# A change to a kernel

A Trainium2 kernel in Tile. Each change is traced through the code before it is run; then its result is given, and at the end why.

## The reference

~~~python
import jax, jax.numpy as jnp
from jax import lax
import numpy as np
D_MODEL = 1024
BATCH = 1
SEQ = 256
DEPTH = 2
CHUNK = 64
N_META = 16
CONV_WIDTH = 31
POOL_WINDOWS = (2, 4, 8, 16)
N_POOL_GROUPS = len(POOL_WINDOWS)
POOL_GROUP = D_MODEL // N_POOL_GROUPS
D_FF = 2816
N_EXPERTS = 8
TOP_K = 2
D_FF_EXPERT = 3584
N_MIX_A = (DEPTH + 1) // 2
N_MIX_B = DEPTH // 2
N_DENSE = (DEPTH + 1) // 2
N_MOE = DEPTH // 2
RMS_EPS = 1e-6
LN_EPS = 1e-5
kernel_name = "hybrid_conv_pool_moe_encoder"
def rms_norm(x, g):
    xf = x.astype(jnp.float32)
    y = xf * lax.rsqrt(jnp.mean(xf * xf, axis=-1, keepdims=True) + RMS_EPS)
    return y.astype(x.dtype) * g
def layer_norm(x, g, b):
    xf = x.astype(jnp.float32)
    mu = jnp.mean(xf, axis=-1, keepdims=True)
    var = jnp.mean(jnp.square(xf - mu), axis=-1, keepdims=True)
    y = (xf - mu) * lax.rsqrt(var + LN_EPS)
    return y.astype(x.dtype) * g + b
def conformer_conv(h, w_pw1, b_pw1, w_dw, b_dw, ln_g, ln_b, w_pw2, b_pw2):
    u = h @ w_pw1 + b_pw1
    a, gate = jnp.split(u, 2, axis=-1)
    u = a * jax.nn.sigmoid(gate)
    u = lax.conv_general_dilated(
        u, w_dw[:, None, :].astype(u.dtype),
        window_strides=(1,), padding=((CONV_WIDTH - 1, 0),),
        dimension_numbers=("NWC", "WIO", "NWC"),
        feature_group_count=D_MODEL) + b_dw
    u = jax.nn.silu(layer_norm(u, ln_g, ln_b))
    return u @ w_pw2 + b_pw2
def multiscale_pool(h, w_group, scale):
    B, L, _ = h.shape
    hg = h.reshape(B, L, N_POOL_GROUPS, POOL_GROUP).astype(jnp.float32)
    pos = jnp.arange(L)
    outs = []
    for gi, w in enumerate(POOL_WINDOWS):
        xg = hg[:, :, gi, :]
        cs = jnp.cumsum(xg, axis=1)
        cs_shift = jnp.pad(cs, ((0, 0), (w, 0), (0, 0)))[:, :L]
        count = jnp.minimum(pos + 1, w).astype(jnp.float32)[None, :, None]
        outs.append((cs - cs_shift) / count - xg)
    pooled = jnp.stack(outs, axis=2).astype(h.dtype)
    mixed = jnp.einsum("blgc,gcd->blgd", pooled, w_group)
    return mixed.reshape(B, L, D_MODEL) * scale
def swiglu(h, w_gate, w_up, w_down):
    return (jax.nn.silu(h @ w_gate) * (h @ w_up)) @ w_down
def moe_swiglu(h, w_router, e_gate, e_up, e_down):
    logits = (h @ w_router).astype(jnp.float32)
    top_vals, top_idx = lax.top_k(logits, TOP_K)
    top_w = jax.nn.softmax(top_vals, axis=-1)
    combine = jnp.sum(jax.nn.one_hot(top_idx, N_EXPERTS, dtype=jnp.float32)
                      * top_w[..., None], axis=-2).astype(h.dtype)
    y = jnp.zeros_like(h)
    for e in range(N_EXPERTS):
        y = y + combine[..., e:e + 1] * swiglu(h, e_gate[e], e_up[e], e_down[e])
    return y
def setup_inputs(seed: int = 0) -> dict:
    key = jax.random.key(seed)
    ks = iter(jax.random.split(key, 32))
    D = D_MODEL
    def nrm(shape, fan_in):
        return jax.random.normal(next(ks), shape, jnp.float32) * (fan_in ** -0.5)
    def gain(shape):
        return 1.0 + 0.05 * jax.random.normal(next(ks), shape, jnp.float32)
    def bias(shape):
        return 0.02 * jax.random.normal(next(ks), shape, jnp.float32)
    return {
        "x": jax.random.normal(next(ks), (BATCH, SEQ, D), jnp.float32),
        "meta_tokens": jax.random.normal(next(ks), (N_META, D), jnp.float32),
        "conv_w_pw1": nrm((N_MIX_A, D, 2 * D), D),
        "conv_b_pw1": bias((N_MIX_A, 2 * D)),
        "conv_w_dw": nrm((N_MIX_A, CONV_WIDTH, D), CONV_WIDTH),
        "conv_b_dw": bias((N_MIX_A, D)),
        "conv_ln_g": gain((N_MIX_A, D)),
        "conv_ln_b": bias((N_MIX_A, D)),
        "conv_w_pw2": nrm((N_MIX_A, D, D), D),
        "conv_b_pw2": bias((N_MIX_A, D)),
        "pool_w_group": nrm((N_MIX_B, N_POOL_GROUPS, POOL_GROUP, POOL_GROUP), POOL_GROUP),
        "pool_scale": gain((N_MIX_B, D)),
        "ffn_w_gate": nrm((N_DENSE, D, D_FF), D),
        "ffn_w_up": nrm((N_DENSE, D, D_FF), D),
        "ffn_w_down": nrm((N_DENSE, D_FF, D), D_FF),
        "moe_w_router": nrm((N_MOE, D, N_EXPERTS), D),
        "moe_w_gate": nrm((N_MOE, N_EXPERTS, D, D_FF_EXPERT), D),
        "moe_w_up": nrm((N_MOE, N_EXPERTS, D, D_FF_EXPERT), D),
        "moe_w_down": nrm((N_MOE, N_EXPERTS, D_FF_EXPERT, D), D_FF_EXPERT),
        "mix_norm_g": gain((DEPTH, D)),
        "ffn_norm_g": gain((DEPTH, D)),
        "final_norm_g": gain((D,)),
    }
def reference(x, meta_tokens,
              conv_w_pw1, conv_b_pw1, conv_w_dw, conv_b_dw, conv_ln_g, conv_ln_b,
              conv_w_pw2, conv_b_pw2,
              pool_w_group, pool_scale,
              ffn_w_gate, ffn_w_up, ffn_w_down,
              moe_w_router, moe_w_gate, moe_w_up, moe_w_down,
              mix_norm_g, ffn_norm_g, final_norm_g):
    B = x.shape[0]
    meta = jnp.broadcast_to(meta_tokens[None].astype(x.dtype), (B, N_META, D_MODEL))
    h = jnp.concatenate([meta, x], axis=1)
    for i in range(DEPTH):
        j = i // 2
        hn = rms_norm(h, mix_norm_g[i])
        if i % 2 == 0:
            h = h + conformer_conv(hn, conv_w_pw1[j], conv_b_pw1[j], conv_w_dw[j],
                                   conv_b_dw[j], conv_ln_g[j], conv_ln_b[j],
                                   conv_w_pw2[j], conv_b_pw2[j])
        else:
            h = h + multiscale_pool(hn, pool_w_group[j], pool_scale[j])
        hn = rms_norm(h, ffn_norm_g[i])
        if i % 2 == 0:
            h = h + swiglu(hn, ffn_w_gate[j], ffn_w_up[j], ffn_w_down[j])
        else:
            h = h + moe_swiglu(hn, moe_w_router[j], moe_w_gate[j], moe_w_up[j], moe_w_down[j])
    h = h[:, N_META:]
    return rms_norm(h, final_norm_g)
_drawn_inputs = setup_inputs
def setup_inputs(seed=0):
    import zlib
    import numpy as np
    out = dict(_drawn_inputs(seed))
    spreads = {}
    factors = {'conv_ln_b': 3.159}
    for name, (base, spread) in spreads.items():
        noise = np.random.default_rng([zlib.crc32(name.encode()), seed]).standard_normal(out[name].shape)
        drawn = base * np.exp(spread * noise) if base else spread * noise
        out[name] = __import__('jax').numpy.asarray(drawn.astype(out[name].dtype))
    for name, factor in factors.items():
        out[name] = (out[name] * factor).astype(out[name].dtype)
    return out
~~~

## The kernel

This version passes the check below. Parts that the changes do not touch are left out, as marked.

~~~python
import numpy as np
import concourse.bass as bass
import concourse.tile as tile
from concourse import mybir
F32 = mybir.dt.float32
F32R = mybir.dt.float32r
I32 = mybir.dt.int32
U32 = mybir.dt.uint32
AF = mybir.ActivationFunctionType
OP = mybir.AluOpType
PSUM = bass.MemoryType.PSUM
D = 1024
SEQ = 256
META = 16
T = SEQ + META
KC = D // 128
TAPS = 31
DFF = 2816
FC = DFF // 128
FH = FC // 2
NE = 8
DFE = 3584
FT = DFE // 512
WINDOWS = (2, 4, 8, 16)
RMS_EPS = 1e-6
LN_EPS = 1e-5
RAW, RAW_BUFS = 2048, 9
UNIT, W_BUFS = 1024, 6
PE_TAPS = ((4, 7), (5, TAPS), (6, TAPS), (7, TAPS))
DG = 8
ABOUT = 5
SECOND_AT = (4, 1)
POOL_AFTER = (2, 4, 6, 7)
COLS = {}
# ... lines 35 to 40 left out
NSMALL = _o
class Weights:
    def __init__(self, nc, raw_pool, hi_pool, lo_pool, tiles):
        self.nc, self.raw_pool, self.hi_pool, self.lo_pool = nc, raw_pool, hi_pool, lo_pool
        self.tiles, self.units = tiles, []
        for i, (_, sizes) in enumerate(tiles):
            s = 0
            for n in sizes:
                self.units.append((i, s, n))
                s += n
        self.raw, self.done, self.ahead = {}, {}, W_BUFS
        self.loaded = self.n_hi = self.n_lo = self.used = self.freed = 0
    def load(self, parts=False):
        if self.loaded == len(self.tiles):
            return
        src, sizes = self.tiles[self.loaded]
        t = self.raw_pool.tile([128, RAW], F32, name="raw")
        s = 0
        for n in sizes if parts else [sum(sizes)]:
            self.nc.sync.dma_start(t[:, s:s + n], src[:, s:s + n])
            s += n
        self.raw[self.loaded] = t
        self.loaded += 1
    def hi(self, upto=None):
        end = min(self.freed + self.ahead, len(self.units))
        while self.n_hi < (end if upto is None else min(end, upto)):
            i, s, n = self.units[self.n_hi]
            hi = self.hi_pool.tile([128, UNIT], F32R, name="w_hi")
            lo = self.lo_pool.tile([128, UNIT], F32R, name="w_lo")
            self.nc.scalar.copy(hi[:, :n], self.raw[i][:, s:s + n])
            self.done[self.n_hi] = (hi[:, :n], lo[:, :n])
            self.n_hi += 1
    def lo(self):
        while self.n_lo < self.n_hi:
            i, s, n = self.units[self.n_lo]
            hi, lo = self.done[self.n_lo]
            self.nc.vector.tensor_sub(lo, self.raw[i][:, s:s + n], hi.bitcast(F32))
            self.n_lo += 1
            if self.n_lo == len(self.units) or self.units[self.n_lo][0] != i:
                del self.raw[i]
                self.load()
    def next(self):
        self.used += 1
        assert self.used <= self.n_lo
        return self.done.pop(self.used - 1)
    def release(self, n=1):
        self.freed += n
        self.hi()
def body(tc, xT, w_pw1, w_pw2, w_gu, w_dn, w_pool, m_gate, m_up, m_down, small, final_g, out):
    from contextlib import ExitStack
    nc = tc.nc
    PE, ACT, DVE, POOL = nc.tensor, nc.scalar, nc.vector, nc.gpsimd
    ctx = ExitStack()
    def pool(stack, name, bufs=1, **kw):
        return stack.enter_context(tc.tile_pool(name=name, bufs=bufs, reuse_waits="tile", **kw))
    ctx.enter_context(tc.manual_schedule())
    consts = pool(ctx, "consts")
# ... lines 98 to 100 left out
    sm = consts.tile([128, NSMALL], F32)
    nc.scalar.dma_start(sm, small)
    def col(name, i):
        return sm[:, COLS[name]][:, i:i + 1]
# ... lines 105 to 108 left out
    tmp = pool(dense, "tmp", 2, side="right")
    h = hp.tile([128, KC, T], F32, name="h")
# ... lines 111 to 125 left out
    def moe_tile(w, i):
        e, f = steps[i]
        for p in range(2):
            tiles.append((w[e, f, p], [1024, 1024]))
# ... lines 130 to 135 left out
    W = Weights(nc, raw_pool, hi_pool, lo_pool, tiles)
    for i in range(RAW_BUFS):
        W.load(parts=i < 2)
    diff = consts.tile([128, SEQ], F32)
    POOL.iota(diff, pattern=[[1, SEQ]], base=0, channel_multiplier=-1,
              allow_small_or_imprecise_dtypes=True)
    diff_m = consts.tile([META, META], F32)
    POOL.iota(diff_m, pattern=[[1, META]], base=META, channel_multiplier=-1,
              allow_small_or_imprecise_dtypes=True)
    slots = consts.tile([128, 128], F32)
    POOL.iota(slots, pattern=[[1, 128]], base=0, channel_multiplier=0,
              allow_small_or_imprecise_dtypes=True)
    mean = consts.tile([128, 128], F32)
    DVE.memset(mean, 1.0 / D)
    avg = consts.tile([128, 128], F32)
    DVE.memset(avg, 1.0 / 128)
    neg_avg = consts.tile([128, 128], F32)
    DVE.memset(neg_avg, -1.0 / 128)
    ones = consts.tile([128, 128], F32)
    DVE.memset(ones, 1.0)
    eps = consts.tile([128, 2], F32)
    DVE.memset(eps[:, 0:1], RMS_EPS)
    DVE.memset(eps[:, 1:2], LN_EPS)
    ident = consts.tile([128, 128], F32)
    DVE.tensor_scalar(ident, diff[:, :128], 0.0, None, op0=OP.is_equal)
    before = consts.tile([128, 128], F32)
    DVE.tensor_scalar(before, diff[:, :128], 0.0, None, op0=OP.is_gt)
    wr = consts.tile([128, KC, NE], F32)
    spare = consts.tile([128, 1], F32)
    def table(func):
        ACT.activation(spare, eps[:, 0:1], func)
    def rsqrt(dst, ms, e, scratch, n, p=128):
        ev = RMS_EPS if e == 0 else LN_EPS
        s = scratch.tile([p, n], F32, name="rs_s", bufs=1)
        ACT.activation(s, ms, AF.Sqrt, bias=eps[:p, e:e + 1])
        r0 = scratch.tile([p, n], F32, name="rs_r", bufs=1)
        DVE.reciprocal(r0, s)
        t1 = scratch.tile([p, n], F32, name="rs_t", bufs=1)
        DVE.scalar_tensor_tensor(t1, r0, -0.5, r0, op0=OP.mult, op1=OP.mult)
        DVE.scalar_tensor_tensor(t1, ms, ev, t1, op0=OP.add, op1=OP.mult)
        DVE.scalar_tensor_tensor(dst, t1, 1.5, r0, op0=OP.add, op1=OP.mult)
    def mm3(ps, w, x, first, last):
        PE.matmul(ps, lhsT=w[0], rhs=x[0], start=first, stop=False)
        PE.matmul(ps, lhsT=w[0], rhs=x[1], start=False, stop=False)
        PE.matmul(ps, lhsT=w[1], rhs=x[0], start=False, stop=last)
    xh = act.tile([128, KC, T], F32R, name="xh")
    xl = act.tile([128, KC, T], F32R, name="xl")
    rstd = act.tile([128, T], F32, name="rstd")
    ssq = act.tile([128, T], F32, name="ssq")
    def split(hi, lo, src):
        ACT.copy(hi, src)
        DVE.tensor_sub(lo, src, hi.bitcast(F32))
    def scaled_hi(k, src, g):
        ACT.activation(xh[:, k], src, AF.Copy, scale=g)
    def scaled_lo(k, src, g):
        DVE.scalar_tensor_tensor(xl[:, k], src, g, xh[:, k].bitcast(F32), op0=OP.mult,
                                 op1=OP.subtract)
    def blocks(w, n):
        return [t.rearrange("p (k m) -> p k m", k=n) for t in w]
    def column(psum, behind, x=(xh, xl)):
        ps = psum.tile([128, T], F32, name="mm")
        wh, wl = blocks(W.next(), KC)
        for k in range(KC):
            mm3(ps, (wh[:, k], wl[:, k]), (x[0][:, k], x[1][:, k]), k == 0, k == KC - 1)
        W.release()
        behind(ps)
        W.lo()
    def square(src, **kw):
        sq = tmp.tile([128, T], F32, name="sq", bufs=3)
        ACT.activation(sq, src, AF.Square, **kw)
        return sq
    def add_square(total, m, src):
        if m == 0:
            ACT.activation(total, src, AF.Square)
        else:
            DVE.tensor_add(total, total, square(src))
    def add_mean(ps, n, x):
        PE.matmul(ps, lhsT=mean, rhs=x, start=(n == 0), stop=(n == KC - 1))
    with ExitStack() as cs:
# ... lines 215 to 217 left out
        psum = pool(cs, "cps", 5, space=PSUM)
        pstat = pool(cs, "cst", 1, space=PSUM)
        u = cv.tile([128, KC, TAPS - 1 + T], F32, name="u")
        v = cv.tile([128, KC, T], F32, name="v")
# ... lines 222 to 229 left out
        ms = pstat.tile([128, T], F32, name="ms")
# ... lines 231 to 253 left out
        def build_diags():
            if not pe_taps:
                return
            group = pe_taps.pop(0)
            t = dg_pool.tile([128, DG, 128], F32, name="dg")
            for i, (c, j) in enumerate(group):
                ACT.activation(t[:, i], ident, AF.Copy, scale=col("w_dw", c * TAPS + j))
            diags.append((group, t))
        sig = {}
        def glu_gate(c, ps):
            if c == 0:
                W.lo()
                for k in range(KC):
                    add_mean(ms, k, v[:, k])
                rsqrt(rstd, ms, 0, tmp, T)
            a = tmp.tile([128, T], F32, name="hn")
            DVE.tensor_mul(a, ps, rstd)
            sig[c] = tmp.tile([128, T], F32, name="sig")
            ACT.activation(sig[c], a, AF.Sigmoid, bias=col("b_pw1", KC + c))
        def glu(c, ps):
            b = tmp.tile([128, T], F32, name="hn")
            DVE.tensor_mul(b, ps, rstd)
            DVE.scalar_tensor_tensor(u[:, c, TAPS - 1:], b, col("b_pw1", c), sig.pop(c), op0=OP.add,
                                     op1=OP.mult)
# ... lines 278 to 287 left out
        mu = pstat.tile([128, T], F32, name="mu")
        msq = pstat.tile([128, T], F32, name="ms")
        z0 = cv.tile([128, T], F32, name="z0")
        z = lambda c: z0 if c == ABOUT else v[:, c]
        cm, n_sum, shifted = [], [0], []
        def shift():
            while cm and done:
                c = done.pop(0)
                DVE.tensor_sub(z(c), v[:, c], cm[0])
                shifted.append((c, square(z(c))))
        def sums():
            while shifted:
                c, sq = shifted.pop(0)
                add_mean(msq, n_sum[0], sq)
                add_mean(mu, n_sum[0], z(c))
                n_sum[0] += 1
        pc = {}
        while diags:
            group, t = diags.pop(0)
            for i, (c, j) in enumerate(group):
                if j == 0:
                    pc[c] = psum.tile([128, T], F32, name="mm")
# ... lines 310 to 323 left out
            if ABOUT in done and not cm:
                cm.append(pstat.tile([128, T], F32, name="cm"))
# ... lines 326 to 337 left out
        sh = sx.tile([128, KC, T], F32R, name="sh")
        slo = sx.tile([128, KC, T], F32R, name="slo")
        d2 = tmp.tile([128, T], F32, name="hn")
        ACT.activation(d2, mu, AF.Square)
        var = tmp.tile([128, T], F32, name="sig")
# ... lines 343 to 345 left out
        dr = cv.tile([128, T], F32, name="dr")
        DVE.tensor_mul(dr, mu, rstd)
        s = None
        for k in range(KC + 1):
            prev = s
            if k < KC:
                n = tmp.tile([128, T], F32, name="hn")
                DVE.tensor_mul(n, z(k), rstd)
                DVE.tensor_sub(n, n, dr)
                s = tmp.tile([128, T], F32, name="sig")
# ... lines 356 to 358 left out
        def mixed(m, ps):
            DVE.scalar_tensor_tensor(h[:, m], ps, col("b_pw2", m), h[:, m], op0=OP.add, op1=OP.add)
            scaled_hi(m, h[:, m], col("ffn_g0", m))
            scaled_lo(m, h[:, m], col("ffn_g0", m))
            add_square(ssq, m, h[:, m])
        ws = [blocks(W.next(), KC) for _ in range(4)]
        ps4 = [psum.tile([128, T], F32, name="mm") for _ in range(4)]
# ... lines 366 to 378 left out
    h3 = h[:, :, META:]
    toks = ((0, META, 128), (1, META + 128, 128), (2, 0, META))
    po = pool(dense, "po", side="right")
    y_t = po.tile([128, 2, D], F32, name="y_t")
    y_m = po.tile([META, D], F32, name="y_m")
    band = po.tile([128, 4, SEQ], F32R, name="band")
    band_m = po.tile([META, 4, META], F32R, name="band_m")
    def make_band(dst, diff, n, scratch):
        c0 = scratch.tile([n[0], n[1]], F32, name="b0", bufs=1)
        eq = scratch.tile([n[0], n[1]], F32, name="b1", bufs=1)
        DVE.tensor_scalar(eq, diff, 0.0, None, op0=OP.is_equal)
        for i, w in enumerate(WINDOWS):
            DVE.tensor_scalar(c0, diff, 0.0, 1.0 / w, op0=OP.is_ge, op1=OP.mult)
            DVE.scalar_tensor_tensor(c0, diff, float(w), c0, op0=OP.is_lt, op1=OP.mult)
            DVE.tensor_sub(dst[:, i], c0, eq)
    with ExitStack() as cs:
        ff = pool(cs, "ff", side="right")
        psum = pool(cs, "fps", 3, space=PSUM)
        pstat = pool(cs, "fst", 1, space=PSUM)
        ppool = pool(cs, "fpt", 2, space=PSUM)
        gh = ff.tile([128, FH, T], F32R, name="gh")
        gl = ff.tile([128, FH, T], F32R, name="gl")
        ms = pstat.tile([128, T], F32, name="ms")
        sl = {}
        def gate(s, f, ps):
            if s == 0 and f == 0:
                PE.matmul(ms, lhsT=mean, rhs=ssq, start=True, stop=True)
                rsqrt(rstd, ms, 0, tmp, T)
            a = tmp.tile([128, T], F32, name="hn")
            DVE.tensor_mul(a, ps, rstd)
            sl[f] = tmp.tile([128, T], F32, name="sig")
            ACT.activation(sl[f], a, AF.Silu)
        def up(f, ps):
            b = tmp.tile([128, T], F32, name="hn")
            DVE.tensor_mul(b, ps, rstd)
            DVE.tensor_mul(b, b, sl.pop(f))
            split(gh[:, f], gl[:, f], b)
        st = pstat.tile([128, 3], F32, name="st")
        def pool_sums():
            for b, t0, n in toks:
                PE.matmul(st[:n, b:b + 1], lhsT=ssq[:, t0:t0 + n], rhs=mean[:, 0:1], start=True,
                          stop=True)
        def pool_products(g):
            wh, wl = blocks(W.next(), 2)
            pt = ppool.tile([128, 2, 256], F32, name="pt")
            pm = ppool.tile([META, 256], F32, name="pm", bufs=1)
            for b, t0, n in toks:
                ps = pm if b == 2 else pt[:, b]
                for c in range(2):
                    k = 2 * g + c
                    x = (xh[:, k, t0:t0 + n], xl[:, k, t0:t0 + n])
                    mm3(ps, x, (wh[:, c], wl[:, c]), c == 0, c == 1)
            W.release()
            d = slice(g * 256, g * 256 + 256)
            ACT.copy(y_t[:, :, d], pt)
            ACT.copy(y_m[:, d], pm)
            W.lo()
        for s in range(2):
# ... lines 437 to 447 left out
            for m in range(KC):
                ps = psum.tile([128, T], F32, name="mm")
                for k0, n in ((0, 6), (6, 5)):
                    wh, wl = blocks(W.next(), n)
                    for k in range(n):
                        mm3(ps, (wh[:, k], wl[:, k]), (gh[:, k0 + k], gl[:, k0 + k]),
                            k0 + k == 0, k0 + k == FH - 1)
                    W.release()
                    if k0 == 0:
                        W.lo()
                DVE.tensor_add(h[:, m], ps, h[:, m])
                if s == 1:
                    g = col("mix_g1", m)
                    scaled_hi(m, h[:, m], g)
                    scaled_lo(m, h[:, m], g)
                    add_square(ssq, m, h[:, m])
                W.lo()
                if s == 1 and m in POOL_AFTER[:-1]:
                    pool_products(POOL_AFTER.index(m))
        pool_products(3)
        pool_sums()
        rst = po.tile([128, 3], F32, name="rst")
        for p, c in ((128, slice(0, 2)), (META, slice(2, 3))):
            rsqrt(rst[:p, c], st[:p, c], 0, ff, c.stop - c.start, p)
    res = pool(ctx, "res")
    xth = res.tile([128, 2, D], F32R, name="xth")
    xtl = res.tile([128, 2, D], F32R, name="xtl")
    rc = res.tile([128, 2, NE, 2], F32, name="rc")
    posm = res.tile([128, 2, NE], F32, name="posm")
    cnt_i = res.tile([128, 1], I32, name="cnt_i")
    rt = pool(ctx, "rt")
    with ExitStack() as cs:
        yp = pool(cs, "yp", side="right")
        psum = pool(cs, "pps", 2, space=PSUM)
        ptr = pool(cs, "ptr", 4, space=PSUM)
        pacc = pool(cs, "pacc", 1, space=PSUM)
        yh, yl = (t.rearrange("p k t -> p (k t)")[:, :2 * D].rearrange("p (b d) -> p b d", b=2)
                  for t in (xh, xl))
        ymh = yp.tile([META, D], F32R, name="ymh")
        yml = yp.tile([META, D], F32R, name="yml")
        lgT = pacc.tile([NE, SEQ], F32, name="lgT")
        tr = {}
        def weigh(d):
            d = slice(d * 512, d * 512 + 512)
            for hi, lo, src, r in ((yh[:, 0, d], yl[:, 0, d], y_t[:, 0, d], rst[:, 0:1]),
                                   (yh[:, 1, d], yl[:, 1, d], y_t[:, 1, d], rst[:, 1:2]),
                                   (ymh[:, d], yml[:, d], y_m[:, d], rst[:META, 2:3])):
                ACT.activation(hi, src, AF.Copy, scale=r)
                DVE.scalar_tensor_tensor(lo, src, r, hi.bitcast(F32), op0=OP.mult, op1=OP.subtract)
        def window(m):
            d = slice(m * 128, m * 128 + 128)
            g = m // 2
            ps = psum.tile([128, SEQ], F32, name="po")
            PE.matmul(ps, lhsT=yh[:, 0, d], rhs=band[:, g], start=True, stop=False)
            PE.matmul(ps, lhsT=yl[:, 0, d], rhs=band[:, g], start=False, stop=False)
            PE.matmul(ps[:, 128:], lhsT=yh[:, 1, d], rhs=band[:, g, :128], start=False, stop=False)
            PE.matmul(ps[:, 128:], lhsT=yl[:, 1, d], rhs=band[:, g, :128], start=False, stop=False)
            PE.matmul(ps[:, :META], lhsT=ymh[:, d], rhs=band_m[:, g], start=False, stop=False)
            PE.matmul(ps[:, :META], lhsT=yml[:, d], rhs=band_m[:, g], start=False, stop=True)
            DVE.scalar_tensor_tensor(h3[:, m], ps, col("pool_scale", m), h3[:, m],
                                     op0=OP.mult, op1=OP.add)
        def to_tokens(m):
            PE.matmul(lgT, lhsT=wr[:, m], rhs=h3[:, m], start=(m == 0), stop=(m == KC - 1))
            for t in range(2):
                if m % 4 == 0:
                    tr[t] = ptr.tile([128, 512], F32, name="tr")
                PE.transpose(tr[t][:, m % 4 * 128:(m % 4 + 1) * 128],
                             h3[:, m, t * 128:(t + 1) * 128], ident)
        def token_split(half):
            s = slice(half * 512, half * 512 + 512)
            for t in range(2):
                split(xth[:, t, s], xtl[:, t, s], tr[t])
        def token_squares(half):
            for t in range(2):
                ACT.activation(tr[t], tr[t], AF.Square, accum_out=sq4[:, half, t:t + 1])
        sq4 = rt.tile([128, 2, 2], F32, name="sq4")
        weigh(0)
        for m in range(KC + 1):
            if m == 2:
                weigh(1)
            if m < KC:
                window(m)
            if m:
                to_tokens(m - 1)
            if m == 4:
                token_split(0)
                token_squares(0)
        lgs = rt.tile([NE, SEQ], F32, name="lgs")
        DVE.tensor_copy(lgs, lgT)
        pl = psum.tile([128, 2, NE], F32, name="po")
        for t in range(2):
            PE.transpose(pl[:, t], lgs[:, t * 128:(t + 1) * 128], ident[:NE, :NE])
        lg = rt.tile([128, 2, NE], F32, name="lg")
        DVE.tensor_copy(lg, pl)
        m8 = rt.tile([128, 2, 8], F32, name="m8")
        ix = rt.tile([128, 2, 8], U32, name="ix")
        ixf = rt.tile([128, 2, 8], F32, name="ixf")
        for t in range(2):
            DVE.max(m8[:, t], lg[:, t])
            DVE.max_index(ix[:, t], m8[:, t], lg[:, t])
        DVE.tensor_copy(ixf, ix)
        oh = rt.tile([128, 2, 2, NE], F32, name="oh")
        sel = rt.tile([128, 2, NE], F32, name="sel")
        for t in range(2):
            for r in range(2):
                DVE.tensor_scalar(oh[:, t, r], slots[:, :NE], ixf[:, t, r:r + 1], None,
                                  op0=OP.is_equal)
        DVE.tensor_add(sel, oh[:, :, 0], oh[:, :, 1])
        pp = psum.tile([128, 3, NE], F32, name="po")
        PE.matmul(pp[:, 0], lhsT=before, rhs=sel[:, 0], start=True, stop=True)
        PE.matmul(pp[:, 1], lhsT=before, rhs=sel[:, 1], start=True, stop=False)
        PE.matmul(pp[:, 1], lhsT=ones, rhs=sel[:, 0], start=False, stop=True)
        PE.matmul(pp[:, 2], lhsT=ones, rhs=sel[:, 0], start=True, stop=False)
        PE.matmul(pp[:, 2], lhsT=ones, rhs=sel[:, 1], start=False, stop=True)
        token_split(1)
        DVE.scalar_tensor_tensor(posm, pp[:, 0:2], 1.0, sel, op0=OP.add, op1=OP.mult)
        DVE.tensor_scalar(posm, posm, -1.0, None, op0=OP.add)
        token_squares(1)
        mst = rt.tile([128, 2], F32, name="mst")
        mxc = rt.tile([128, 1], F32, name="mxc")
        DVE.reduce_max(mxc, pp[:, 2], axis=mybir.AxisListType.X)
        DVE.tensor_copy(cnt_i, mxc)
    def factors_of_tokens():
        DVE.tensor_add(mst, sq4[:, 0], sq4[:, 1])
        DVE.tensor_scalar(mst, mst, 1.0 / D, None, op0=OP.mult)
        rst = rt.tile([128, 2], F32, name="rst3")
        rsqrt(rst, mst, 0, rt, 2)
        dl = rt.tile([128, 2], F32, name="dl")
        DVE.tensor_sub(dl, m8[:, :, 1], m8[:, :, 0])
        DVE.tensor_mul(dl, dl, rst)
        ex = rt.tile([128, 2], F32, name="ex")
        ACT.activation(ex, dl, AF.Exp)
        den = rt.tile([128, 2], F32, name="den")
        DVE.tensor_scalar(den, ex, 1.0, None, op0=OP.add)
        wt = rt.tile([128, 2, 2], F32, name="wt")
        DVE.reciprocal(wt[:, :, 0], den)
        DVE.tensor_mul(wt[:, :, 1], wt[:, :, 0], ex)
        for t in range(2):
            DVE.tensor_scalar(rc[:, t, :, 0], oh[:, t, 0], wt[:, t, 0:1], None, op0=OP.mult)
            DVE.scalar_tensor_tensor(rc[:, t, :, 0], oh[:, t, 1], wt[:, t, 1:2], rc[:, t, :, 0],
                                     op0=OP.mult, op1=OP.add)
            DVE.tensor_copy(rc[:, t, :, 1], rst[:, t:t + 1].to_broadcast([128, NE]))
        table(AF.Silu)
# ... lines 591 to 593 left out
    yacc = acc.tile([128, 2, D], F32, name="yacc")
    grow = acc.tile([128, D], F32, name="grow")
    nc.scalar.dma_start(grow, bass.AP(tensor=final_g.tensor, offset=final_g.offset,
                                      ap=[[0, 128], [1, D]]))
    def assign(P, e, base):
        for t in range(2):
            if base:
                DVE.tensor_scalar(P[:, t], slots, float(base), posm[:, t, e:e + 1], op0=OP.add,
                                  op1=OP.is_equal)
            else:
                DVE.tensor_scalar(P[:, t], slots, posm[:, t, e:e + 1], None, op0=OP.is_equal)
    def gather(e, pm, tiles, base):
        P, xgh, xgl, PT, cr = tiles
        def features(kk):
            ps = pm.tile([128, 512], F32, name="m")
# ... lines 609 to 622 left out
        def factors():
            ps = pm.tile([128, 512], F32, name="m")
            for t in range(2):
                PE.transpose(ps[:, t * 128:(t + 1) * 128], P[:, t].bitcast(F32), ident)
            for t in range(2):
                PE.matmul(ps[:, 256:258], lhsT=P[:, t].bitcast(F32), rhs=rc[:, t, e],
                          start=(t == 0), stop=(t == 1))
            ACT.copy(PT, ps[:, :256])
            DVE.tensor_copy(cr, ps[:, 256:258])
        return ([lambda: assign(P, e, base)]
                + [lambda kk=kk: features(kk) for kk in range(0, KC, 2)] + [factors])
    def scatter(py, PT, cr, pm, ws):
        yh = ws.tile([128, D], F32R, name="yh", bufs=1)
        yl = ws.tile([128, D], F32R, name="yl", bufs=1)
        def weigh(s):
            ACT.activation(yh[:, s], py[:, s], AF.Copy, scale=cr[:, 0:1])
            DVE.scalar_tensor_tensor(yl[:, s], py[:, s], cr[:, 0:1], yh[:, s].bitcast(F32),
                                     op0=OP.mult, op1=OP.subtract)
        def add(t, s):
            ps = pm.tile([128, 512], F32, name="m")
            PE.matmul(ps, lhsT=PT[:, t * 128:(t + 1) * 128], rhs=yh[:, s], start=True, stop=False)
            PE.matmul(ps, lhsT=PT[:, t * 128:(t + 1) * 128], rhs=yl[:, s], start=False, stop=True)
            DVE.tensor_add(yacc[:, t, s], ps, yacc[:, t, s])
        ss = [slice(0, 512), slice(512, 1024)]
        return ([lambda s=s: weigh(s) for s in ss] + [lambda: None]
                + [lambda t=t, s=s: add(t, s) for t in range(2) for s in ss])
    with ExitStack() as cs:
# ... lines 650 to 653 left out
        pm = pool(cs, "mpm", 2, space=PSUM)
        experts, side = {}, []
        def beside():
            W.release()
            if side:
                side.pop(0)()
            W.lo()
        def expert_tiles():
            return (ws.tile([128, 2, 128], F32R, name="P"),
                    ws.tile([128, KC, 128], F32R, name="xgh"),
                    ws.tile([128, KC, 128], F32R, name="xgl"),
                    ws.tile([128, 256], F32R, name="PT"), ws.tile([128, 2], F32, name="cr"))
        def flip_tiles():
            return (ws.tile([128, 512], F32R, name="hh"), ws.tile([128, 512], F32R, name="hl"))
        spares = {}
        def start_expert(e):
            tiles = spares.pop("expert", None) or expert_tiles()
            experts[e] = tiles[1:]
            return gather(e, pm, tiles, 0)
        def project(ps, e, mid=None):
            xgh, xgl = experts[e][:2]
            for k in range(KC):
                if k % 2 == 0:
                    wh, wl = blocks(W.next(), 2)
                if k == 4 and mid:
                    mid()
                PE.matmul(ps, lhsT=xgh[:, k], rhs=wh[:, k % 2], start=(k == 0), stop=False)
                PE.matmul(ps, lhsT=xgl[:, k], rhs=wh[:, k % 2], start=False, stop=False)
                PE.matmul(ps, lhsT=xgh[:, k], rhs=wl[:, k % 2], start=False, stop=(k == KC - 1))
                if k % 2 and k < KC - 1:
                    beside()
        def flip(h_t, tiles=None):
            ps = pm.tile([128, 512], F32, name="m")
            for j in range(4):
                PE.transpose(ps[:, j * 128:(j + 1) * 128], h_t[:, j * 128:(j + 1) * 128], ident)
            hh, hl = tiles or flip_tiles()
            split(hh, hl, ps)
            return hh, hl
        def down(py, hh, hl, f, half_done=None):
            for i in range(8):
                s, j = divmod(i, 4)
# ... lines 695 to 706 left out
        def second_groups():
# ... lines 708 to 712 left out
            sl = ws.tile([128, 512], F32, name="sl")
            with tc.If(count > 128), ExitStack() as cs:
                wp = pool(cs, "ow", 1)
                ht = wp.tile([128, 512], F32, name="ht", bufs=1)
                def products(ps, xs, src, first=True, last=True):
                    w = wp.tile([128, 512], F32, name="w", bufs=2)
                    nc.sync.dma_start(w, src)
                    for i, x in enumerate(xs):
                        PE.matmul(ps, lhsT=x.bitcast(F32), rhs=w, start=first and i == 0,
                                  stop=last and i == len(xs) - 1)
                for e in range(NE):
                    for piece in gather(e, pm, tiles, 128):
                        piece()
                    py = py_pool.tile([128, D], F32, name="py")
                    for f in range(FT):
                        pg = pg_pool.tile([128, 512], F32, name="pg")
                        pu = pu_pool.tile([128, 512], F32, name="pu")
# ... lines 730 to 745 left out
        pieces = start_expert(0)
        for piece in pieces[:-1]:
            piece()
        factors_of_tokens()
        pieces[-1]()
# ... lines 751 to 755 left out
        for e, f in steps:
            if (e, f) == steps[-1]:
                W.ahead = 3
            pg = pg_pool.tile([128, 512], F32, name="pg")
# ... lines 760 to 762 left out
            sl = ws.tile([128, 512], F32, name="sl")
# ... lines 764 to 766 left out
            pu = pu_pool.tile([128, 512], F32, name="pu")
            project(pu, e)
            ht = ws.tile([128, 512], F32, name="ht")
# ... lines 770 to 774 left out
            if prev:
# ... lines 776 to 780 left out
                if pf == 0:
                    py = py_pool.tile([128, D], F32, name="py")
# ... lines 783 to 789 left out
        pieces = scatter(py, *experts.pop(NE - 1)[2:], pm, ws)
        sq = ws.tile([128, 2, 2], F32, name="sq", bufs=1)
        r = ws.tile([128, 2], F32, name="r", bufs=1)
        o = [ws.tile([128, D], F32, name="o", tag="xgh") for _ in range(2)]
        def half_done(s):
            pieces[s]()
            c = slice(s * 512, s * 512 + 512)
            for t in range(2):
                pieces[3 + 2 * t + s]()
                ACT.activation(o[t][:, c], yacc[:, t, c], AF.Square, accum_out=sq[:, s, t:t + 1])
# ... lines 800 to 832 left out
    wr = i["moe_w_router"][0].reshape(KC, 128, NE).transpose(1, 0, 2).reshape(128, KC * NE)
    parts = {"b_pw1": chunks(i["conv_b_pw1"][0]), "w_dw": dw, "b_dw": chunks(i["conv_b_dw"][0]),
             "ln_g": chunks(i["conv_ln_g"][0]), "ln_b": chunks(i["conv_ln_b"][0]),
             "b_pw2": chunks(i["conv_b_pw2"][0]), "mix_g0": chunks(i["mix_norm_g"][0]),
             "mix_g1": chunks(i["mix_norm_g"][1]), "ffn_g0": chunks(i["ffn_norm_g"][0]),
             "ffn_g1": chunks(i["ffn_norm_g"][1]), "pool_scale": chunks(i["pool_scale"][0]),
             "w_router": wr}
# ... lines 840 to 842 left out
def kernel(**inputs):
    import concourse.bacc as bacc
    from concourse.bass_utils import run_bass_kernel_spmd
    nc = bacc.Bacc("TRN2", target_bir_lowering=False, num_devices=1)
    arrays = layout({n: np.asarray(v) for n, v in inputs.items()})
    aps = {n: nc.dram_tensor(n, a.shape, mybir.dt.from_np(a.dtype), kind="ExternalInput").ap()
           for n, a in arrays.items()}
    out = nc.dram_tensor("out_0", (SEQ, D), F32, kind="ExternalOutput").ap()
    with tile.TileContext(nc) as tc:
        body(tc, out=out, **aps)
    r = run_bass_kernel_spmd(nc, [arrays], core_ids=[0])
    return r.results[0]["out_0"].reshape(1, SEQ, D)
~~~

## The check

Each version is built for the chip and then run in the instruction-level simulator with its race detector on. The run must end, and the outputs must be finite and agree with the reference within bounds. A version can fail by a data race, a semaphore race, a deadlock, NaN or inf, wrong values, a read of memory that it has not written, or a refusal by the build. The simulator fills memory that was never written with NaN and refuses most reads of bytes that still belong to an earlier tile. Tile gives a tile its slot at its first write; tiles of one tag take their slots in the order in which the code first writes them, while other ready work may be reordered; a deadlock over slots is found when the kernel is built.

## Change 1, to the kernel above

~~~diff
--- before.py
+++ after.py
@@ -4,6 +4,7 @@
 from concourse import mybir
 F32 = mybir.dt.float32
 F32R = mybir.dt.float32r
+BF16 = mybir.dt.bfloat16
 I32 = mybir.dt.int32
 U32 = mybir.dt.uint32
 AF = mybir.ActivationFunctionType
@@ -143,7 +144,7 @@
     POOL.iota(diff_m, pattern=[[1, META]], base=META, channel_multiplier=-1,
               allow_small_or_imprecise_dtypes=True)
     slots = consts.tile([128, 128], F32)
-    POOL.iota(slots, pattern=[[1, 128]], base=0, channel_multiplier=0,
+    POOL.iota(slots, pattern=[[1, 128]], base=1, channel_multiplier=0,
               allow_small_or_imprecise_dtypes=True)
     mean = consts.tile([128, 128], F32)
     DVE.memset(mean, 1.0 / D)
@@ -151,15 +152,15 @@
     DVE.memset(avg, 1.0 / 128)
     neg_avg = consts.tile([128, 128], F32)
     DVE.memset(neg_avg, -1.0 / 128)
-    ones = consts.tile([128, 128], F32)
+    ones = consts.tile([128, 128], BF16)
     DVE.memset(ones, 1.0)
     eps = consts.tile([128, 2], F32)
     DVE.memset(eps[:, 0:1], RMS_EPS)
     DVE.memset(eps[:, 1:2], LN_EPS)
     ident = consts.tile([128, 128], F32)
     DVE.tensor_scalar(ident, diff[:, :128], 0.0, None, op0=OP.is_equal)
-    before = consts.tile([128, 128], F32)
-    DVE.tensor_scalar(before, diff[:, :128], 0.0, None, op0=OP.is_gt)
+    upto = consts.tile([128, 128], BF16)
+    DVE.tensor_scalar(upto, diff[:, :128], 0.0, None, op0=OP.is_ge)
     wr = consts.tile([128, KC, NE], F32)
     spare = consts.tile([128, 1], F32)
     def table(func):
@@ -415,24 +416,21 @@
             split(gh[:, f], gl[:, f], b)
         st = pstat.tile([128, 3], F32, name="st")
         def pool_sums():
-            for b, t0, n in toks:
-                PE.matmul(st[:n, b:b + 1], lhsT=ssq[:, t0:t0 + n], rhs=mean[:, 0:1], start=True,
+            for b, t0, _ in toks:
+                PE.matmul(st[:, b:b + 1], lhsT=ssq[:, t0:t0 + 128], rhs=mean[:, 0:1], start=True,
                           stop=True)
-        def pool_products(g):
+        def pool_products(g, between=None):
             wh, wl = blocks(W.next(), 2)
-            pt = ppool.tile([128, 2, 256], F32, name="pt")
-            pm = ppool.tile([META, 256], F32, name="pm", bufs=1)
-            for b, t0, n in toks:
-                ps = pm if b == 2 else pt[:, b]
-                for c in range(2):
-                    k = 2 * g + c
+            ps = [ppool.tile([128, 256], F32, name="pt") for _ in range(2)]
+            ps.append(ppool.tile([META, 256], F32, name="pm", bufs=1))
+            for c in range(2):
+                k = 2 * g + c
+                for b, t0, n in toks:
                     x = (xh[:, k, t0:t0 + n], xl[:, k, t0:t0 + n])
-                    mm3(ps, x, (wh[:, c], wl[:, c]), c == 0, c == 1)
-            W.release()
-            d = slice(g * 256, g * 256 + 256)
-            ACT.copy(y_t[:, :, d], pt)
-            ACT.copy(y_m[:, d], pm)
-            W.lo()
+                    mm3(ps[b], x, (wh[:, c], wl[:, c]), c == 0, c == 1)
+                if c == 0 and between:
+                    between()
+            return ps
         for s in range(2):
             for f in range(FH):
                 column(psum, lambda ps: gate(s, f, ps))
@@ -452,23 +450,47 @@
                     for k in range(n):
                         mm3(ps, (wh[:, k], wl[:, k]), (gh[:, k0 + k], gl[:, k0 + k]),
                             k0 + k == 0, k0 + k == FH - 1)
+                    if k0 == 0:
+                        W.release()
+                        W.lo()
+                last = s == 1 and m == KC - 1
+                if not last:
                     W.release()
-                    if k0 == 0:
-                        W.lo()
                 DVE.tensor_add(h[:, m], ps, h[:, m])
                 if s == 1:
                     g = col("mix_g1", m)
+                    if last:
+                        sq = square(h[:, m])
+                        DVE.tensor_add(ssq, ssq, sq)
                     scaled_hi(m, h[:, m], g)
                     scaled_lo(m, h[:, m], g)
-                    add_square(ssq, m, h[:, m])
-                W.lo()
+                    if not last:
+                        add_square(ssq, m, h[:, m])
+                if not last:
+                    W.lo()
                 if s == 1 and m in POOL_AFTER[:-1]:
-                    pool_products(POOL_AFTER.index(m))
-        pool_products(3)
-        pool_sums()
+                    i = POOL_AFTER.index(m)
+                    y = pool_products(i)
+                    for b, t in enumerate((y_t[:, 0], y_t[:, 1], y_m)):
+                        ACT.copy(t[:, i * 256:i * 256 + 256], y[b])
+                    W.release()
+                    W.lo()
+        y = pool_products(3, pool_sums)
         rst = po.tile([128, 3], F32, name="rst")
-        for p, c in ((128, slice(0, 2)), (META, slice(2, 3))):
-            rsqrt(rst[:p, c], st[:p, c], 0, ff, c.stop - c.start, p)
+        rsqrt(rst, st, 0, ff, 3)
+        yh, yl = (t.rearrange("p k t -> p (k t)")[:, :2 * D].rearrange("p (b d) -> p b d", b=2)
+                  for t in (xh, xl))
+        ym = {}
+        def weigh(g, src, pool, **kw):
+            d = slice(g * 256, g * 256 + 256)
+            ym[g] = [pool.tile([META, 256], F32R, name="ym", **kw) for _ in range(2)]
+            for b, hi, lo in ((0, yh[:, 0, d], yl[:, 0, d]), (1, yh[:, 1, d], yl[:, 1, d]),
+                              (2, *ym[g])):
+                r = rst[:META if b == 2 else 128, b:b + 1]
+                ACT.activation(hi, src[b], AF.Copy, scale=r)
+                DVE.scalar_tensor_tensor(lo, src[b], r, hi.bitcast(F32), op0=OP.mult,
+                                         op1=OP.subtract)
+        weigh(3, y, tmp, tag="hn")
     res = pool(ctx, "res")
     xth = res.tile([128, 2, D], F32R, name="xth")
     xtl = res.tile([128, 2, D], F32R, name="xtl")
@@ -479,104 +501,120 @@
     with ExitStack() as cs:
         yp = pool(cs, "yp", side="right")
         psum = pool(cs, "pps", 2, space=PSUM)
-        ptr = pool(cs, "ptr", 4, space=PSUM)
-        pacc = pool(cs, "pacc", 1, space=PSUM)
-        yh, yl = (t.rearrange("p k t -> p (k t)")[:, :2 * D].rearrange("p (b d) -> p b d", b=2)
-                  for t in (xh, xl))
-        ymh = yp.tile([META, D], F32R, name="ymh")
-        yml = yp.tile([META, D], F32R, name="yml")
-        lgT = pacc.tile([NE, SEQ], F32, name="lgT")
+        ptr = pool(cs, "ptr", 2, space=PSUM)
+        iw = yp.tile([128, KC, 128 + NE], F32, name="iw")
+        for k in range(KC):
+            POOL.tensor_copy(iw[:, k, :128], ident)
+        POOL.tensor_copy(iw[:, :, 128:], wr)
+        lg = rt.tile([128, 2, NE], F32, name="lg")
         tr = {}
-        def weigh(d):
-            d = slice(d * 512, d * 512 + 512)
-            for hi, lo, src, r in ((yh[:, 0, d], yl[:, 0, d], y_t[:, 0, d], rst[:, 0:1]),
-                                   (yh[:, 1, d], yl[:, 1, d], y_t[:, 1, d], rst[:, 1:2]),
-                                   (ymh[:, d], yml[:, d], y_m[:, d], rst[:META, 2:3])):
-                ACT.activation(hi, src, AF.Copy, scale=r)
-                DVE.scalar_tensor_tensor(lo, src, r, hi.bitcast(F32), op0=OP.mult, op1=OP.subtract)
         def window(m):
             d = slice(m * 128, m * 128 + 128)
             g = m // 2
+            o = slice(m % 2 * 128, m % 2 * 128 + 128)
             ps = psum.tile([128, SEQ], F32, name="po")
             PE.matmul(ps, lhsT=yh[:, 0, d], rhs=band[:, g], start=True, stop=False)
             PE.matmul(ps, lhsT=yl[:, 0, d], rhs=band[:, g], start=False, stop=False)
             PE.matmul(ps[:, 128:], lhsT=yh[:, 1, d], rhs=band[:, g, :128], start=False, stop=False)
             PE.matmul(ps[:, 128:], lhsT=yl[:, 1, d], rhs=band[:, g, :128], start=False, stop=False)
-            PE.matmul(ps[:, :META], lhsT=ymh[:, d], rhs=band_m[:, g], start=False, stop=False)
-            PE.matmul(ps[:, :META], lhsT=yml[:, d], rhs=band_m[:, g], start=False, stop=True)
+            PE.matmul(ps[:, :META], lhsT=ym[g][0][:, o], rhs=band_m[:, g], start=False, stop=False)
+            PE.matmul(ps[:, :META], lhsT=ym[g][1][:, o], rhs=band_m[:, g], start=False, stop=True)
             DVE.scalar_tensor_tensor(h3[:, m], ps, col("pool_scale", m), h3[:, m],
                                      op0=OP.mult, op1=OP.add)
+        parts = ((6, 7), (0, 1, 2), (3, 4, 5))
         def to_tokens(m):
-            PE.matmul(lgT, lhsT=wr[:, m], rhs=h3[:, m], start=(m == 0), stop=(m == KC - 1))
+            i = [m in p for p in parts].index(True)
+            j = parts[i].index(m)
             for t in range(2):
-                if m % 4 == 0:
-                    tr[t] = ptr.tile([128, 512], F32, name="tr")
-                PE.transpose(tr[t][:, m % 4 * 128:(m % 4 + 1) * 128],
-                             h3[:, m, t * 128:(t + 1) * 128], ident)
-        def token_split(half):
-            s = slice(half * 512, half * 512 + 512)
+                if j == 0:
+                    tr[i, t] = ptr.tile([128, 3, 128 + NE], F32, name="tr%d" % i, bufs=2)
+                PE.matmul(tr[i, t][:, j], lhsT=h3[:, m, t * 128:(t + 1) * 128], rhs=iw[:, m],
+                          start=True, stop=True)
             for t in range(2):
-                split(xth[:, t, s], xtl[:, t, s], tr[t])
-        def token_squares(half):
+                p = tr[i, t][:, j, 128:]
+                if m == parts[0][0]:
+                    DVE.tensor_copy(lg[:, t], p)
+                else:
+                    DVE.tensor_add(lg[:, t], p, lg[:, t])
+        def feature_part(i, t):
+            p = parts[i]
+            tok = lambda x: x[:, t, p[0] * 128:(p[-1] + 1) * 128].rearrange("p (k d) -> p k d", d=128)
+            return tr[i, t][:, :len(p), :128], tok(xth), tok(xtl)
+        def token_hi(i):
             for t in range(2):
-                ACT.activation(tr[t], tr[t], AF.Square, accum_out=sq4[:, half, t:t + 1])
-        sq4 = rt.tile([128, 2, 2], F32, name="sq4")
-        weigh(0)
-        for m in range(KC + 1):
-            if m == 2:
-                weigh(1)
-            if m < KC:
-                window(m)
-            if m:
-                to_tokens(m - 1)
-            if m == 4:
-                token_split(0)
+                src, hi, _ = feature_part(i, t)
+                ACT.copy(hi, src)
+        def token_lo(i):
+            for t in range(2):
+                src, hi, lo = feature_part(i, t)
+                DVE.tensor_sub(lo, src, hi.bitcast(F32))
+        def token_squares(i):
+            for t in range(2):
+                src = feature_part(i, t)[0]
+                ACT.activation(src, src, AF.Square, accum_out=sq6[:, i, t:t + 1])
+        sq6 = rt.tile([128, 3, 2], F32, name="sq6")
+        weigh(0, (y_t[:, 0, 0:256], y_t[:, 1, 0:256], y_m[:, 0:256]), yp, bufs=6)
+        order = [m for p in parts for m in p]
+        for i in range(KC + 1):
+            if i < KC:
+                window(order[i])
+            if i in (0, 2):
+                d = slice((i // 2 + 1) * 256, (i // 2 + 2) * 256)
+                weigh(i // 2 + 1, (y_t[:, 0, d], y_t[:, 1, d], y_m[:, d]), yp, bufs=6)
+            if i:
+                to_tokens(order[i - 1])
+            if i == 3:
+                token_hi(0)
+                token_lo(0)
                 token_squares(0)
-        lgs = rt.tile([NE, SEQ], F32, name="lgs")
-        DVE.tensor_copy(lgs, lgT)
-        pl = psum.tile([128, 2, NE], F32, name="po")
-        for t in range(2):
-            PE.transpose(pl[:, t], lgs[:, t * 128:(t + 1) * 128], ident[:NE, :NE])
-        lg = rt.tile([128, 2, NE], F32, name="lg")
-        DVE.tensor_copy(lg, pl)
+            if i == 6:
+                token_hi(1)
+                token_lo(1)
+                token_squares(1)
+            if i in (4, 7):
+                W.release(1 if i == 4 else 1)
+                W.lo()
+        token_hi(2)
         m8 = rt.tile([128, 2, 8], F32, name="m8")
         ix = rt.tile([128, 2, 8], U32, name="ix")
-        ixf = rt.tile([128, 2, 8], F32, name="ixf")
         for t in range(2):
             DVE.max(m8[:, t], lg[:, t])
+        for t in range(2):
             DVE.max_index(ix[:, t], m8[:, t], lg[:, t])
-        DVE.tensor_copy(ixf, ix)
         oh = rt.tile([128, 2, 2, NE], F32, name="oh")
-        sel = rt.tile([128, 2, NE], F32, name="sel")
-        for t in range(2):
-            for r in range(2):
-                DVE.tensor_scalar(oh[:, t, r], slots[:, :NE], ixf[:, t, r:r + 1], None,
-                                  op0=OP.is_equal)
+        sel = rt.tile([128, 2, NE], BF16, name="sel")
+        ids = rt.tile([128, 2, 2], F32, name="ids")
+        DVE.tensor_scalar(ids, ix[:, :, 0:2], 1.0, None, op0=OP.add)
+        DVE.tensor_tensor(oh, slots[:, None, None, :NE].to_broadcast([128, 2, 2, NE]),
+                          ids[:, :, :, None].to_broadcast([128, 2, 2, NE]), op=OP.is_equal)
         DVE.tensor_add(sel, oh[:, :, 0], oh[:, :, 1])
         pp = psum.tile([128, 3, NE], F32, name="po")
-        PE.matmul(pp[:, 0], lhsT=before, rhs=sel[:, 0], start=True, stop=True)
-        PE.matmul(pp[:, 1], lhsT=before, rhs=sel[:, 1], start=True, stop=False)
-        PE.matmul(pp[:, 1], lhsT=ones, rhs=sel[:, 0], start=False, stop=True)
-        PE.matmul(pp[:, 2], lhsT=ones, rhs=sel[:, 0], start=True, stop=False)
-        PE.matmul(pp[:, 2], lhsT=ones, rhs=sel[:, 1], start=False, stop=True)
-        token_split(1)
-        DVE.scalar_tensor_tensor(posm, pp[:, 0:2], 1.0, sel, op0=OP.add, op1=OP.mult)
-        DVE.tensor_scalar(posm, posm, -1.0, None, op0=OP.add)
-        token_squares(1)
+        PE.matmul(pp[:, 1], lhsT=ones, rhs=sel[:, 0], start=True, stop=False)
+        PE.matmul(pp[:, 1], lhsT=upto, rhs=sel[:, 1], start=False, stop=True)
+        PE.matmul(pp[:, 0], lhsT=upto, rhs=sel[:, 0], start=True, stop=True)
+        DVE.tensor_mul(posm, pp[:, 0:2], sel)
+        pc = psum.tile([128, NE], F32, name="po")
+        for t in range(2):
+            PE.matmul(pc, lhsT=ones, rhs=sel[:, t], start=(t == 0), stop=(t == 1))
+        def after_assign():
+            token_lo(2)
+            token_squares(2)
+            mxc = rt.tile([128, 1], F32, name="mxc")
+            DVE.reduce_max(mxc, pc, axis=mybir.AxisListType.X)
+            DVE.tensor_copy(cnt_i, mxc)
+    ex = rt.tile([128, 2], F32, name="ex")
+    rst = rt.tile([128, 2], F32, name="rst3")
+    def factors_of_tokens():
         mst = rt.tile([128, 2], F32, name="mst")
-        mxc = rt.tile([128, 1], F32, name="mxc")
-        DVE.reduce_max(mxc, pp[:, 2], axis=mybir.AxisListType.X)
-        DVE.tensor_copy(cnt_i, mxc)
-    def factors_of_tokens():
-        DVE.tensor_add(mst, sq4[:, 0], sq4[:, 1])
+        DVE.tensor_add(mst, sq6[:, 0], sq6[:, 1])
+        DVE.tensor_add(mst, mst, sq6[:, 2])
         DVE.tensor_scalar(mst, mst, 1.0 / D, None, op0=OP.mult)
-        rst = rt.tile([128, 2], F32, name="rst3")
         rsqrt(rst, mst, 0, rt, 2)
         dl = rt.tile([128, 2], F32, name="dl")
         DVE.tensor_sub(dl, m8[:, :, 1], m8[:, :, 0])
         DVE.tensor_mul(dl, dl, rst)
-        ex = rt.tile([128, 2], F32, name="ex")
         ACT.activation(ex, dl, AF.Exp)
+    def weights_of_tokens():
         den = rt.tile([128, 2], F32, name="den")
         DVE.tensor_scalar(den, ex, 1.0, None, op0=OP.add)
         wt = rt.tile([128, 2, 2], F32, name="wt")
@@ -744,10 +782,14 @@
                     for piece in scatter(py, PT, cr, pm, ws):
                         piece()
         pieces = start_expert(0)
-        for piece in pieces[:-1]:
+        pieces[0]()
+        after_assign()
+        for i, piece in enumerate(pieces[1:-1]):
             piece()
-        factors_of_tokens()
-        pieces[-1]()
+            if i == 0:
+                factors_of_tokens()
+        weights_of_tokens()
+        side.append(pieces[-1])
         for t in range(2):
             side.append(lambda t=t: DVE.tensor_add(yacc[:, t], xth[:, t].bitcast(F32),
                                                    xtl[:, t].bitcast(F32)))
~~~

### Trace

1. Hunks in order.
 - `BF16` added. `slots` iota base becomes 1. `ones` becomes BF16. `before` (F32, `is_gt`) becomes `upto` (BF16, `is_ge`).
 - `pool_sums` writes all 128 rows of each `st` column. `pool_products` uses two `pt` tiles and one `pm`, with `c` outermost, an optional `between`, and returns the tiles.
 - Down loop: the last unit is not released, and `ssq` is updated before the split. Copies to `y_t`/`y_m` move to the caller. One `rsqrt(rst, st, 0, ff, 3)`. `weigh(3, y, tmp, tag="hn")` reads PSUM directly.
 - Router block: `lgT` and the transposes become a matmul with `iw`; tags `tr0..tr2`; `lg` is summed on DVE; order 6,7,0..5; two `W.release` calls.
 - Routing: `ids`, a broadcast `oh`, BF16 `sel`, 1-based `posm`, `pc`, and a deferred `after_assign`. Factors are split into two functions; the last gather piece goes to `side`.

2. Does `pool_sums` stay in range? `toks` gives t0 = 16, 144, 0, so the slices are 16:144, 144:272 and 0:128, inside T = 272. Column 2 now has finite rows 16..127, so the 128-row `rsqrt` reads nothing unwritten. Each `start=True` clears bits and not data, as the Trainium skill's PSUM page states, so the earlier columns survive.

3. Can the interleaved groups in `pool_products` destroy one another? For c=0 then c=1 there are three open sums, but `ps[0]`, `ps[1]` and `ps[2]` are separate tiles and hence separate banks, and `st` is another. Banks: fps 3, fst 2 (`ms`, `st`), fpt 2+1, total 8. The second call reuses both `pt` slots after the three ACT copies, which precede it in the code. No circular wait.

4. Last down trip, m=7, s=1. `sq` has 3 buffers. `ssq` gets all eight squares before `pool_sums`, which runs between c=0 and c=1 of `pool_products(3)`. `y_t` columns 768:1024 are no longer written. The later reads take `y_t` at 0:256, 256:512 and 512:768 only.

5. Weight accounting. Let the last column's first unit be a. After its release freed=a+1 and hi/lo reach a+7. Units a+1 and a+2 are then taken by `next`, within `n_lo`. Both stay unreleased until i=4 and i=7, each releasing 1, then freed=used=a+3. The new ACT split at i=4 needs the slot of an older unit, whose PE reads were issued before the windows. It waits on nothing behind it. `1 if i == 4 else 1` is merely redundant.

6. Does `weigh(3)` overwrite live `xh`? `yh[:,0,768:1024]` is flat 768..1023 of `xh`, in k=2 and 3; `yh[:,1,768:1024]` is flat 1792..2047, in k=6 and 7, which group 3 reads. All pool products precede it and the view is of the same tile, so the write after read is tracked. `weigh(0..2)` later write disjoint columns. DVE reads one PSUM tensor and one SBUF tensor, which is legal.

7. `ym[3]` takes both `hn` slots of `tmp` (2 buffers, 1 KiB each in 1088-byte slots). No printed line asks for another `hn` before windows 6 and 7 read them. Groups 0..2 take six `yp` slots with `bufs=6`. Group 1 is written at i=0 and first read at i=4 (m=2); group 2 at i=2 and read at i=6 (m=4). Column `o` is 0:128 for even m and 128:256 for odd m, inside 256.

8. Router PSUM: `po` 2, `tr0`, `tr1`, `tr2` 2 each, total 8. A `tr` tile is 3·136·4 = 1632 bytes, inside one bank. `iw` holds the identity and `wr`; POOL copies SBUF to SBUF. SBUF in `yp` goes from 8192 to 4352+6144 = 10496 bytes; the full total cannot be formed.

9. Trips: i=0 window(6). i=1 `to_tokens(6)` writes `tr[0,t][:,0]` and copies to `lg`. i=2 m=7 gives j=1 and adds. i=3 m=0, then part 0 (j 0 and 1) is split and squared. i=6 handles part 1 after m=2 at i=5. i=8 m=5 completes part 2. Part 0 maps to columns 768:1024, part 1 to 0:384, part 2 to 384:768, covering 1024. The unwritten third block of `tr0` is excluded by `:len(p)`. `lg` is copied once and added seven times.

10. Routing values. `diff[p,j]=j-p`, so `upto` is 1 for p ≤ j, an inclusive count. A token that is first for its expert gets 1 and matches slot value 1; an unselected one gets 0 and matches none. For base 128, slot+128 spans 129..256, also right. `ids = ix+1` matches `slots` 1..8 in `oh`. The broadcast operands have three free dims, steps (0,0,1) and (2,1,0), within three-dimensional patterns. BF16 holds 0 and 1 exactly and sums form in fp32. Group `pp[:,1]` closes before `pp[:,0]` starts; `pp[:,2]` is neither written nor read. `pc` takes the other `po` slot.

11. Name binding: does `rst` go wrong? `weigh` uses body's `rst`, rebound to `rst3` only after the router block, after its last call. `factors_of_tokens` and `weights_of_tokens` want `rst3`. `ex` is likewise shared. `pc`, formerly a dict of the conv phase, is rebound and read by `after_assign` with no printed rebind between.

12. `after_assign` runs after its `with` block has closed. It reads `tr[2,t]` and `pc`, and writes `tr[2,t]` in place. Does another tile own those banks by then? Before it, the expert block only opens pools and runs `pieces[0]`, which is `assign` and writes `P` in SBUF. A slot is given at first write; the first printed PSUM request afterwards is in `features`, issued after `after_assign`. Releases depend on all accessors of a tile, so a later tile waits for the reads of the tile whose bank it takes, all earlier in order. No cycle and no stolen bytes appear. Whether the builder rejects a closed pool's tile is not shown.

13. Order of deferred work: `token_lo(2)` fills `xtl` before the yacc adds. `sq6` part 2 is written before `factors_of_tokens`. `cnt_i` is written then too; its load is not printed (second_groups is partly left out). `weights_of_tokens` fills `rc` before `side` runs factors. Step (0,0) calls `beside` three times per project, so factors and two yacc adds drain in the first project. `PT` is needed only at expert 0's scatter, much later.

14. Weighing. Values, slots, banks and weight counts all close. The riskiest new access is `after_assign` touching `tr2` and `pc` after their pools close; it closes on its position before the first `features` piece together with releases that follow all accessors. Remaining doubts are a builder refusal there, SBUF space, and an unseen use of `ones` in F32. Forecast: pass.

Verdict before the run: it passes the check (chance of passing: 72 in 100).

### Result

The version passed the check.

## Why change 1 passed

A near version gave wrong values:

~~~text
output 0 (1, 256, 1024): relative error 1.195e+00 (under 2e-2 is asked for); farthest at (0, 155, 749): 12.295614242553711 for -4.424304962158203
~~~

From that version to this one:

~~~diff
--- before.py
+++ after.py
@@ -594,5 +594,4 @@
         PE.matmul(pp[:, 0], lhsT=upto, rhs=sel[:, 0], start=True, stop=True)
         DVE.tensor_mul(posm, pp[:, 0:2], sel)
-        token_squares(2)
         pc = psum.tile([128, NE], F32, name="po")
         for t in range(2):
@@ -600,4 +599,5 @@
         def after_assign():
             token_lo(2)
+            token_squares(2)
             mxc = rt.tile([128, 1], F32, name="mxc")
             DVE.reduce_max(mxc, pc, axis=mybir.AxisListType.X)
~~~

`token_squares` overwrites its source: `ACT.activation(src, src, AF.Square, accum_out=sq6[:, i, t:t + 1])` leaves squares in `tr[i, t]`. Change 1 breaks the former `split` into `token_hi` and `token_lo`, and `token_lo` reads that same PSUM tile again. For part 2, `token_hi(2)` runs early and the rest is put off into `after_assign`. The version is right because `token_lo(2)` stands directly above `token_squares(2)` there.

In the near version `token_squares(2)` stands before `pc`, ahead of the `token_lo(2)` call. `DVE.tensor_sub(lo, src, hi.bitcast(F32))` then computes x² − hi, so `xth` plus `xtl` gives x² instead of x. Tile orders the accesses as the code writes them, so there is no race, only finite wrong values. Part 2 is features 3, 4 and 5, columns 384 to 767. The farthest error, at column 749, lies inside that range, and `DVE.tensor_add(yacc[:, t], xth[:, t].bitcast(F32),` carries these columns towards the output. The wrong split likely reaches the experts too, through `features`, whose body is left out.

The deciding rule comes from the code: an in-place square ends the life of the original value.

On a chip. No chip run of this version is shown, and a pass in the simulator leaves that open.

The trace in hindsight. The forecast was right. The real risk was only half closed. Step 12 notes that `after_assign` "writes `tr[2,t]` in place", and step 13 places `token_lo(2)` before the yacc adds, but no step says that it must also precede `token_squares(2)`. Step 14 instead names the use after the pools close as the riskiest access. Step 12's "only opens pools" rested on left-out lines. The pass settles the doubts of step 14: no builder refusal of the closed-pool tiles, SBUF space sufficient, and no failing unseen use of F32 `ones`. Recounted: PSUM 2 + 6 = 8 banks, `yp` 4352 + 6144 = 10496 bytes, `freed` = `used` = a+3.

To carry over. When a change splits a hi/lo pair and defers the lo half, check that every read of the source precedes any operation that overwrites it in place, here the square with `accum_out`.
